# A change to a kernel

A Trainium2 kernel in Tile for eight cores. Each change is traced through the code before it is run; then its result is given, and at the end why.

## The inputs

From the reference program:

~~~python
D_MODEL = 1024
BATCH = 1
SEQ = 1024
DEPTH = 1
HGRN_EXPAND = 128
HGRN_HEADS = D_MODEL // HGRN_EXPAND
HGRN_DK = HGRN_EXPAND
HGRN_DV = D_MODEL // HGRN_HEADS
HGRN_K_WIDTH = HGRN_HEADS * HGRN_DK
HGRN_V_WIDTH = HGRN_HEADS * HGRN_DV
CHUNK = 64
CONV_CH = D_MODEL
CONV_K = 31
D_FF = 2816
FFN_RESIDUAL = 0.5
N_MOD = 9
EPS = 1e-6
IN_SIZES = (HGRN_K_WIDTH, HGRN_K_WIDTH, HGRN_V_WIDTH, HGRN_V_WIDTH, 2 * CONV_CH, D_MODEL, D_MODEL)
IN_WIDTH = sum(IN_SIZES)
IN_SPLITS = tuple(int(s) for s in np.cumsum(IN_SIZES)[:-1])
kernel_name = "hybrid_hgrn2_conformer_macaron_adaln"
_drawn_inputs = setup_float32
def setup_float32(seed: int = 0) -> dict:
    key = jax.random.key(0)
    ks = jax.random.split(key, 24)
    D, L = D_MODEL, DEPTH
    nrm = lambda k, shape, fan_in: jax.random.normal(k, shape, jnp.float32) * (fan_in ** -0.5)
    gain = lambda k, shape: 1.0 + 0.02 * jax.random.normal(k, shape, jnp.float32)
    small = lambda k, shape: 0.02 * jax.random.normal(k, shape, jnp.float32)
    return {
        "x": jax.random.normal(ks[0], (BATCH, SEQ, D), jnp.float32),
        "c": jax.random.normal(ks[1], (BATCH, D), jnp.float32),
        "ada_w": nrm(ks[2], (L, D, N_MOD * D), D),
        "ada_b": small(ks[3], (L, N_MOD * D)),
        "norm_ffn1": gain(ks[4], (L, D)),
        "ffn1_w_in": nrm(ks[5], (L, D, 2 * D_FF), D),
        "ffn1_w_out": nrm(ks[6], (L, D_FF, D), D_FF),
        "norm_mix": gain(ks[7], (L, D)),
        "mix_w_in": nrm(ks[8], (L, D, IN_WIDTH), D),
        "hgrn_lb": 0.1 * jax.random.normal(ks[9], (L + 1, HGRN_K_WIDTH), jnp.float32),
        "hgrn_g": gain(ks[10], (L, HGRN_V_WIDTH)),
        "hgrn_w_o": nrm(ks[11], (L, HGRN_V_WIDTH, D), HGRN_V_WIDTH),
        "conv_w": nrm(ks[12], (L, CONV_K, CONV_CH), CONV_K),
        "conv_b": small(ks[13], (L, CONV_CH)),
        "conv_ln_g": gain(ks[14], (L, CONV_CH)),
        "conv_ln_b": small(ks[15], (L, CONV_CH)),
        "conv_w_o": nrm(ks[16], (L, CONV_CH, D), CONV_CH),
        "mix_w_out": nrm(ks[17], (L, D, D), D),
        "norm_ffn2": gain(ks[18], (L, D)),
        "ffn2_w_in": nrm(ks[19], (L, D, 2 * D_FF), D),
        "ffn2_w_out": nrm(ks[20], (L, D_FF, D), D_FF),
        "norm_final": gain(ks[21], (D,)),
    }
def setup_float32(seed=0):
    import zlib
    import numpy as np
    out = dict(_drawn_inputs(seed))
    spreads = {}
    factors = {'norm_ffn1': 6.824,
     'norm_mix': 7.402,
     'hgrn_lb': 8.0,
     'hgrn_g': 24.258,
     'conv_b': 64.0,
     'conv_ln_g': 64.0,
     'conv_ln_b': 64.0,
     'norm_ffn2': 25.134,
     'norm_final': 7.779}
    for name, (base, spread) in spreads.items():
        noise = np.random.default_rng([zlib.crc32(name.encode()), seed]).standard_normal(out[name].shape)
        drawn = base * np.exp(spread * noise) if base else spread * noise
        out[name] = __import__('jax').numpy.asarray(drawn.astype(out[name].dtype))
    for name, factor in factors.items():
        out[name] = (out[name] * factor).astype(out[name].dtype)
    return out
def setup_inputs():
    return {k: jnp.asarray(v).astype(jnp.bfloat16) for k, v in setup_float32(0).items()}
~~~

## The kernel

This version passes the check below. Lines that stand in the diff are not repeated here, as marked.

~~~python
from concourse import mybir
from concourse.masks import make_identity
from concourse.replica_groups import get_cc_xor_peer_info
ACT = mybir.ActivationFunctionType
ALU = mybir.AluOpType
BF = mybir.dt.bfloat16
F32 = mybir.dt.float32
GROUPS = [list(range(8))]
P = 128
EPS = 1e-6
LB_FLOOR = 4.5e-5
CORES = ("core_a", "core_b", "hbm")
RING = 18
def input_shard_spec():
    return {
        "x": (None, ("core_a", "core_b"), None),
        "ffn1_w_out": (None, "hbm", None),
        "hgrn_lb": (None, CORES),
        "hgrn_g": (None, CORES),
        "conv_w": (None, None, CORES),
        "conv_b": (None, CORES),
    }
def kernel(tc, ins, outs):
    nc = tc.nc
    sync, act, dve, pool, pe = nc.sync, nc.scalar, nc.vector, nc.gpsimd, nc.tensor
    pid = sync.partition_id()
# ... lines 27 to 34 stand in the diff
        return i
    with (
        tc.sbuf_pool(name="const", bufs=1) as cp,
        tc.sbuf_pool(name="ring", bufs=RING) as rp,
        tc.sbuf_pool(name="work", bufs=1) as wp,
        tc.psum_pool(name="psum", bufs=1) as pp,
    ):
        def mm(name="mm"):
            return pp.tile([P, 512], F32, name=name, tag="mm", bufs=6)
        def tp(name="tp"):
            return pp.tile([P, 8, P], BF, name=name, tag="tp", bufs=2)
        def slot(shape, name):
            t = rp.tile([P, 2048], BF, name=name, tag="w")
            v = t[:]
            if len(shape) == 2:
# ... lines 50 to 73 stand in the diff
        pool.memset(ones128[:], 1.0 / 128)
        cmask = cp.tile([P, P], BF, name="cmask")
        pool.memset(cmask[:], 1.0)
        pool.affine_select(out=cmask[:], in_=cmask[:], compare_op=ALU.is_ge, fill=0.0, base=0,
                           pattern=[[1, P]], channel_multiplier=-1)
# ... lines 79 to 201 stand in the diff
        for c in range(11):
            for h in range(2):
                pe.matmul(po[h][:], lhsT=gT[:, c, 128:256], rhs=wo1[c][:, h * 512 : h * 512 + 512], start=(c == 0), stop=(c == 10))
        act.activation(part[:, 0:512], po[0][:], ACT.Copy)
        dve.tensor_copy(part[:, 512:1024], po[1][:])
        with tc.collective(replica_groups=GROUPS, shared_outs=[recv[:]], sems=1, stream="pair") as cc:
            for arm in tc.SwitchCoreId([mybir.EngineType.Pool], n=128):
                peer = get_cc_xor_peer_info(arm.logical, 1, node_id_4=arm.node_id_4)
                cc.remote_dma(recv[:], part[:], remote_sem=cc.sems[0], pid=peer.peer_pid,
# ... lines 211 to 262 stand in the diff
        dve.tensor_scalar(out=lbs[:, 4:5], in0=lbs[:, 1:2], scalar1=0.5, scalar2=0.5, op0=ALU.mult, op1=ALU.add)
        dve.tensor_scalar(out=lbs[:, 4:5], in0=lbs[:, 4:5], scalar1=LB_FLOOR, scalar2=None, op0=ALU.max)
        dve.tensor_add(lbs[:, 5:6], lbs[:, 4:5], lbs[:, 2:3])
# ... lines 266 to 276 stand in the diff
        for h in range(2):
            dve.scalar_tensor_tensor(out=upad[:, 32 + h * 512 : 32 + (h + 1) * 512], in0=H(tub, h), scalar=1.0, in1=proj("ua", h)[:], op0=ALU.add, op1=ALU.mult)
        vt = wp.tile([P, 8, P], BF, name="vt", tag="b2", bufs=15)
        for h in range(2):
            ps = mm("v")
# ... lines 282 to 301 stand in the diff
            d = wp.tile([P, 1024], F32, name=nm, tag="f4", bufs=8)
            dv = d[:].rearrange("p (n l) -> p n l", l=L)
            ref = bv[:, :, at : at + 1].to_broadcast([P, n, L])
            a0, a1_ = (ref, bv) if reverse else (bv, ref)
            dve.tensor_tensor(out=dv, in0=a0, in1=a1_, op=ALU.subtract)
            return d, dv
        eb = W("eb")
        act.activation(eb[:], b[:], ACT.Exp)
        dec = cp.tile([P, 8], F32, name="dec")
        act.activation(dec[:], b[:].rearrange("p (c l) -> p c l", l=P)[:, :, 127], ACT.Exp)
        qh = W("qh")
        dve.tensor_tensor(out=qh[:], in0=qs[:], in1=eb[:], op=ALU.mult)
        ds_, _ = rel(P, 127, "dS", reverse=True)
        ek = wp.tile([P, 1024], BF, name="ek", tag="b2", bufs=15)
        act.activation(ek[:], ds_[:], ACT.Exp)
        kh = W("kh")
        dve.tensor_tensor(out=kh[:], in0=kk[:], in1=ek[:], op=ALU.mult)
        dd, _ = rel(16, 7, "dD")
        eq = wp.tile([P, 1024], BF, name="eq", tag="b2", bufs=15)
        act.activation(eq[:], dd[:], ACT.Exp)
        q0 = W("q0")
        dve.tensor_tensor(out=q0[:], in0=qs[:], in1=eq[:], op=ALU.mult)
        ek0 = wp.tile([P, 1024], BF, name="ek0", tag="b2", bufs=15)
        act.activation(ek0[:], dd[:], ACT.Exp, scale=-1.0)
        k0 = W("k0")
        dve.tensor_tensor(out=k0[:], in0=kk[:], in1=ek0[:], op=ALU.mult)
        att = [mm("att"), mm("att")]
        A = lambda c: att[c // 4][:, (c % 4) * P : (c % 4 + 1) * P]
        for c in range(8):
            pe.matmul(A(c), lhsT=k0[:, c * P : (c + 1) * P], rhs=q0[:, c * P : (c + 1) * P], start=True, stop=True, skip_group_check=True)
        for L in (128, 64, 32):
            Hh = L // 2
            d, dv = rel(L, Hh - 1, f"d{L}")
            e = wp.tile([P, 1024], BF, name=f"e{L}", tag="b2", bufs=15)
            ev = e[:].rearrange("p (n l) -> p n l", l=L)
            act.activation(ev[:, :, Hh:], dv[:, :, Hh:], ACT.Exp)
            act.activation(ev[:, :, :Hh], dv[:, :, :Hh], ACT.Exp, scale=-1.0)
            x = wp.tile([P, 1024], BF, name=f"x{L}", tag="b2", bufs=15)
            xv = x[:].rearrange("p (n l) -> p n l", l=L)
            qv = qs[:].rearrange("p (n l) -> p n l", l=L)
            kv = kk[:].rearrange("p (n l) -> p n l", l=L)
            dve.tensor_tensor(out=xv[:, :, Hh:], in0=qv[:, :, Hh:], in1=ev[:, :, Hh:], op=ALU.mult)
            dve.tensor_tensor(out=xv[:, :, :Hh], in0=kv[:, :, :Hh], in1=ev[:, :, :Hh], op=ALU.mult)
            for c in range(8):
                for m in range(P // L):
                    s0 = m * L
                    base = c * P + s0
                    pe.matmul(A(c)[s0 : s0 + Hh, s0 + Hh : s0 + L], lhsT=x[:, base : base + Hh], rhs=x[:, base + Hh : base + L],
                              start=True, stop=True, skip_group_check=True)
        cm = cmask[:].bitcast(mybir.dt.uint16).unsqueeze(1).to_broadcast([P, 4, P])
        for h in range(2):
            dve.copy_predicated(attS[:, 4 * h : 4 * h + 4, :], cm, att[h][:].rearrange("p (c t) -> p c t", c=4))
        khp = tp("khp")
        for c in range(8):
            pe.transpose(khp[:, c, :], kh[:, c * P : (c + 1) * P], ident[:])
        khT = wp.tile([P, 8, P], BF, name="khT", tag="b2", bufs=15)
        act.activation(khT[:], khp[:], ACT.Copy)
        U = [mm("U"), mm("U")]
        for c in range(7):
            pe.matmul(U[c // 4][:, (c % 4) * P : (c % 4 + 1) * P], lhsT=khT[:, c, :], rhs=vt[:, c, :], start=True, stop=True)
        S = wp.tile([P, 8, P], F32, name="S", tag="f4", bufs=8)
        Sb = wp.tile([P, 8, P], BF, name="Sb", tag="b2", bufs=15)
        for c in range(1, 8):
            u = U[(c - 1) // 4][:, ((c - 1) % 4) * P : ((c - 1) % 4 + 1) * P]
            if c == 1:
                dve.tensor_copy(S[:, 1, :], u)
            else:
                dve.scalar_tensor_tensor(out=S[:, c, :], in0=S[:, c - 1, :], scalar=dec[:, c - 1 : c], in1=u, op0=ALU.mult, op1=ALU.add)
            if c in (3, 7):
                lo = 1 if c == 3 else 4
                pool.tensor_copy(Sb[:, lo : c + 1, :], S[:, lo : c + 1, :])
        oA = W("oA")
        for h in range(2):
            o = mm("o")
            for c in range(4 * h, 4 * h + 4):
                oc = o[:, (c % 4) * P : (c % 4 + 1) * P]
                pe.matmul(oc, lhsT=vt[:, c, :], rhs=attS[:, c, :], start=True, stop=(c == 0))
                if c:
                    pe.matmul(oc, lhsT=Sb[:, c, :], rhs=qh[:, c * P : (c + 1) * P], start=False, stop=True)
            sq = wp.tile([P, 512], BF, name="sq", tag="sq", bufs=2)
            act.activation(sq[:], o[:], ACT.Square)
            ms = mm("ms")
            pe.matmul(ms[:], lhsT=ones128[:], rhs=sq[:], start=True, stop=True)
            rt = wp.tile([P, 512], F32, name="rt", tag="b2", bufs=15)
            act.activation(rt[:], ms[:], ACT.Ln, bias=epst[:])
            act.activation(rt[:], rt[:], ACT.Exp, scale=-0.5)
            dve.tensor_tensor(out=rt[:], in0=rt[:], in1=o[:], op=ALU.mult)
            dve.tensor_tensor(out=H(oA, h), in0=rt[:], in1=H(og, h), op=ALU.mult)
        oall = wp.tile([P, 8, P], BF, name="oall")
# ... lines 391 to 408 stand in the diff
        for c in range(8):
            for h in range(2):
                pe.matmul(ya[h][:], lhsT=oall[:, c, :], rhs=who[c][:, h * 512 : h * 512 + 512], start=(c == 0), stop=(c == 7))
        mg = W("mg", F32, "ta")
        for h in range(2):
            dve.scalar_tensor_tensor(out=H(mg, h), in0=H(tg, h), scalar=1.0, in1=ya[h][:], op0=ALU.add, op1=ALU.mult)
        mu = mm("mu")
        for c in range(8):
            pe.matmul(mu[:, 0:P], lhsT=ones[:], rhs=yall[:, c, :], start=(c == 0), stop=(c == 7))
        yz = wp.tile([P, 8, P], F32, name="yz", tag="f4", bufs=8)
        dve.tensor_tensor(out=yz[:], in0=yall[:], in1=mu[:, 0:P].unsqueeze(1).to_broadcast([P, 8, P]), op=ALU.subtract)
        ysq = wp.tile([P, 8, P], BF, name="ysq", tag="b2", bufs=15)
        act.activation(ysq[:], yz[:], ACT.Square)
        va = mm("va")
        for c in range(8):
            pe.matmul(va[:, 0:P], lhsT=ones[:], rhs=ysq[:, c, :], start=(c == 0), stop=(c == 7))
        lr = cp.tile([P, P], F32, name="lr")
        act.activation(lr[:], va[:, 0:P], ACT.Ln, bias=epst[:])
        act.activation(lr[:], lr[:], ACT.Exp, scale=-0.5)
        dve.tensor_tensor(out=yz[:], in0=yz[:], in1=lr[:].unsqueeze(1).to_broadcast([P, 8, P]), op=ALU.mult)
        ys = wp.tile([P, 8, P], BF, name="ys", tag="b2", bufs=15)
        for c in range(8):
            act.activation(ys[:, c, :], yz[:, c, :], ACT.Silu, bias=lnb[:, c : c + 1], scale=lng[:, c : c + 1])
        yb = [mm("yb"), mm("yb")]
        for c in range(8):
            for h in range(2):
                pe.matmul(yb[h][:], lhsT=ys[:, c, :], rhs=wco[c][:, h * 512 : h * 512 + 512], start=(c == 0), stop=(c == 7))
        mb = W("mb", F32, "tb")
        mgb = W("mgb")
        for h in range(2):
            dve.scalar_tensor_tensor(out=H(mb, h), in0=tg[:, 1024 + h * 512 : 1536 + h * 512], scalar=1.0, in1=yb[h][:], op0=ALU.add, op1=ALU.mult)
            dve.tensor_tensor(out=H(mgb, h), in0=H(mb, h), in1=H(mg, h), op=ALU.add)
        mt = tp("mt")
        for k in range(8):
            pe.transpose(mt[:, k, :], mgb[:, k * P : (k + 1) * P], ident[:])
        mT = wp.tile([P, 8, P], BF, name="mT", tag="b2", bufs=15)
# ... lines 445 to 458 stand in the diff
        for g in range(6):
            fw = 512 if g < 5 else 256
            pss = []
            for s in range(2):
                sl = []
                kper = 2048 // fw
                for k0_ in range(0, 8, kper):
                    v = slot((kper, fw), f"w2_{g}_{s}_{k0_}")
                    lo = s * 2816 + g * 512
                    wdma(v, w2[0, k0_ * P : (k0_ + kper) * P, lo : lo + fw].rearrange("(k p) c -> p k c", p=P))
                    sl.append(v)
                ps = mm("f2")
                for k in range(8):
                    pe.matmul(ps[:, 0:fw], lhsT=h3[:, k, :], rhs=sl[k // kper][:, k % kper, :], start=(k == 0), stop=(k == 7))
                pss.append(ps)
            sa = wp.tile([P, 512], F32, name="sa2", tag="b2", bufs=15)
            act.activation(sa[:, 0:fw], pss[0][:, 0:fw], ACT.Silu)
            gg = wp.tile([P, 512], BF, name="gg2", tag="gg2", bufs=2)
            dve.tensor_tensor(out=gg[:, 0:fw], in0=sa[:, 0:fw], in1=pss[1][:, 0:fw], op=ALU.mult)
            t = tp("g2t")
            nf = fw // P
            for f in range(nf):
                pe.transpose(t[:, f, :], gg[:, f * P : (f + 1) * P], ident[:])
# ... lines 482 to 502 stand in the diff
~~~

## The check

Each version is built for the chip and then run in the instruction-level simulator with its race detector on. The run must end, and the outputs must be finite and agree with the reference within bounds. A version can fail by a data race, a semaphore race, a deadlock, NaN or inf, wrong values, a read of memory that it has not written, or a refusal by the build. The simulator fills memory that was never written with NaN and refuses most reads of bytes that still belong to an earlier tile. Tile gives a tile its slot at its first write; tiles of one tag take their slots in the order in which the code first writes them, while other ready work may be reordered; a deadlock over slots is found when the kernel is built.

## Change 1, to the kernel above

~~~diff
--- before.py
+++ after.py
@@ -27,8 +27,12 @@
     par = sync.snap(pid % 2)
     sync_dep = mybir.DependencyInfo(mybir.DependencyClass.Sync, mybir.DependencyReason.DATA)
     stream = []
-    def wdma(out, src):
+    def after(i, dep):
+        tc.add_manual_dep(i.ins, dep.ins.name, sync_dep, reason="keep the queue free for an exchange")
+    def wdma(out, src, gate=None):
         i = sync.dma_start(out=out, in_=src)
+        if gate is not None:
+            after(i, gate)
         stream.append(i)
         if len(stream) > 3:
             tc.add_manual_dep(i.ins, stream[-4].ins.name, sync_dep, reason="bounded weight queue")
@@ -50,24 +54,140 @@
                 return v.rearrange("p (a b) -> p a b", a=shape[0])
             return v.rearrange("p (a b c) -> p a b c", a=shape[0], b=shape[1])
         adaw = ins["ada_w"]
+        crow = cp.tile([16, P], BF, name="crow")
+        act.dma_start(out=crow[0:8, :], in_=ins["c"][0].rearrange("(k p) -> k p", p=P))
+        act.dma_start(out=crow[8:16, :], in_=ins["norm_ffn1"][0].rearrange("(k p) -> k p", p=P))
+        arow = cp.tile([72, P], BF, name="arow")
+        act.dma_start(out=arow[:], in_=ins["ada_b"][0].rearrange("(k p) -> k p", p=P))
         a1 = wp.tile([P, 8, 256], BF, name="a1", tag="f4", bufs=8)
         sync.dma_start(out=a1[:], in_=adaw[0, :, _ds(pid * 256, 256)].rearrange("(k p) c -> p k c", p=P))
-        prow = cp.tile([83, P], BF, name="prow")
-        act.dma_start(out=prow[0:8, :], in_=ins["c"][0].rearrange("(k p) -> k p", p=P))
         xt = cp.tile([P, 2, 1024], BF, name="xt")
         sync.dma_start(out=xt[:, 0, :], in_=ins["x"][0, _ds(par * P, P), :])
         sync.dma_start(out=xt[:, 1, :], in_=ins["x"][0, _ds(P - par * P, P), :])
-        for n, key in enumerate(("norm_ffn1", "norm_mix", "norm_ffn2", "conv_ln_g", "conv_ln_b")):
-            act.dma_start(out=prow[8 + 8 * n : 16 + 8 * n, :], in_=ins[key][0].rearrange("(k p) -> k p", p=P))
-        act.dma_start(out=prow[48:49, :], in_=ins["hgrn_g"][:, :])
-        act.dma_start(out=prow[49:50, :], in_=ins["conv_b"][:, :])
-        act.dma_start(out=prow[50:52, :], in_=ins["hgrn_lb"][:, :])
-        act.dma_start(out=prow[52:83, :], in_=ins["conv_w"][0])
-        arow = cp.tile([72, P], BF, name="arow")
-        act.dma_start(out=arow[:], in_=ins["ada_b"][0].rearrange("(k p) -> k p", p=P))
-        gfin = cp.tile([P, 1024], BF, name="gfin")
+        epst = cp.tile([P, 1], F32, name="epst")
+        dve.memset(epst[:], EPS)
+        warm = cp.tile([P, 1], F32, name="warm")
+        act.activation(warm[:], epst[:], ACT.Silu)
         ident = cp.tile([P, P], BF, name="ident")
         make_identity(nc, ident[:])
+        mhalf = cp.tile([P, 2], F32, name="mhalf")
+        pool.memset(mhalf[:], -0.5)
+        cs32 = cp.tile([P, 8], F32, name="cs32")
+        cs = cp.tile([P, 8, 2], BF, name="cs")
+        cps = tp("cps")
+        pe.transpose(cps[:, 0, 0:16], crow[:], ident[0:16, 0:16])
+        act.activation(cs32[:], cps[:, 0, 0:8], ACT.Silu)
+        dve.tensor_copy(cs[:, :, 0], cs32[:])
+        dve.tensor_sub(cs[:, :, 1], cs32[:], cs[:, :, 0])
+        nf1_ = cp.tile([P, 8], F32, name="nf1")
+        dve.tensor_copy(nf1_[:], cps[:, 0, 8:16])
+        nf1 = nf1_[:]
+        adab = cp.tile([P, 72], F32, name="adab")
+        aps = tp("aps")
+        pe.transpose(aps[:, 0, 0:72], arow[:], ident[0:72, 0:72])
+        dve.tensor_copy(adab[:], aps[:, 0, 0:72])
+        modT = cp.tile([P, 72], F32, name="modT")
+        modb = cp.tile([P, 72], BF, name="modb")
+        modl = cp.tile([P, 72], BF, name="modl")
+        def modulation(wt, n, base, nm):
+            ps = mm("modps")
+            for i in range(n):
+                for k in range(8):
+                    pe.matmul(ps[:, 2 * i : 2 * i + 2], lhsT=wt[:, k, i * P : (i + 1) * P], rhs=cs[:, k, :],
+                              start=(k == 0), stop=(k == 7))
+            mine = cp.tile([P, n], F32, name=nm + "mine")
+            last = dve.tensor_reduce(out=mine[:], in_=ps[:, 0 : 2 * n].rearrange("p (n t) -> p n t", t=2), op=ALU.add, axis=mybir.AxisListType.X)
+            every = cp.tile([P, 8, n], F32, name=nm + "every")
+            with tc.collective(replica_groups=GROUPS, shared_outs=[every[:]], sems=1) as cc:
+                inc = cc.remote_dma_broadcast_einops(every[:], mine[:], remote_sem=cc.sems[0], repeat="R p f -> S p R f")
+                cc.wait_inc(cc.sems[0], inc, acquire=[every[:]])
+            w = 8 * n
+            dve.tensor_add(modT[:, base : base + w], every[:].rearrange("p r f -> p (r f)"), adab[:, base : base + w])
+            return last
+        m1_sent = modulation(a1, 2, 0, "m1")
+        def scale_of(j, g, nm):
+            a = cp.tile([P, 8], F32, name=nm)
+            dve.scalar_tensor_tensor(out=a[:], in0=modT[:, 8 * j : 8 * j + 8], scalar=1.0, in1=g, op0=ALU.add, op1=ALU.mult)
+            return a
+        def square_sum(xin, acc):
+            junk = wp.tile([P, 1024], BF, name="junk", tag="b2", bufs=15)
+            act.activation(junk[:, 0 : xin.shape[-1]], xin, ACT.Square, scale=1.0 / 32, accum_out=acc)
+        def rms_halves(halves, nm):
+            ss = cp.tile([P, 2], F32, name=nm + "ss")
+            for i, hv in enumerate(halves):
+                square_sum(hv, ss[:, i : i + 1])
+            rs = cp.tile([P, 1], F32, name=nm + "rs")
+            pool.tensor_scalar(out=rs[:], in0=ss[:, 0:1], scalar1=ss[:, 1:2], scalar2=EPS, op0=ALU.add, op1=ALU.add)
+            pool.tensor_tensor(out=rs[:], in0=rs[:], in1=mhalf[:, 0:1], op=ALU.pow)
+            return rs[:]
+        def to_hT(xin, rs, a, j_sh, out, nm):
+            xn = wp.tile([P, 1024], BF, name="xn", tag="b2", bufs=15)
+            for h in range(2):
+                dve.tensor_scalar(out=xn[:, h * 512 : h * 512 + 512], in0=xin[:, h * 512 : h * 512 + 512], scalar1=rs, scalar2=None, op0=ALU.mult)
+            t = tp("hT" + nm)
+            for k in range(8):
+                pe.transpose(t[:, k, :], xn[:, k * P : (k + 1) * P], ident[:])
+            for k in range(8):
+                sh = modT[:, 8 * j_sh + k : 8 * j_sh + k + 1]
+                if k % 2:
+                    act.activation(out(k), t[:, k, :], ACT.Identity, bias=sh, scale=a[:, k : k + 1])
+                else:
+                    dve.tensor_scalar(out=out(k), in0=t[:, k, :], scalar1=a[:, k : k + 1], scalar2=sh, op0=ALU.mult, op1=ALU.add)
+        ssx = cp.tile([P, 2], F32, name="ssx")
+        for i in range(2):
+            square_sum(xt[:, i, :], ssx[:, i : i + 1])
+        pool.tensor_scalar(out=ssx[:], in0=ssx[:], scalar1=EPS, scalar2=None, op0=ALU.add)
+        rsx = cp.tile([P, 2], F32, name="rsx")
+        pool.tensor_tensor(out=rsx[:], in0=ssx[:], in1=mhalf[:], op=ALU.pow)
+        rs_x = [rsx[:, i : i + 1] for i in range(2)]
+        A1 = scale_of(1, nf1, "A1")
+        h1 = wp.tile([P, 8, 256], BF, name="h1", tag="f4", bufs=8)
+        for i in range(2):
+            to_hT(xt[:, i, :], rs_x[i], A1, 0, lambda k, i=i: h1[:, k, i * P : (i + 1) * P], f"1{i}")
+        prow = cp.tile([67, P], BF, name="prow")
+        prm = cp.tile([P, 67], F32, name="prm")
+        gfin = cp.tile([P, 1024], BF, name="gfin")
+        def late_params():
+            for n, key in enumerate(("norm_mix", "norm_ffn2", "conv_ln_g", "conv_ln_b")):
+                sync.dma_start(out=prow[8 * n : 8 + 8 * n, :], in_=ins[key][0].rearrange("(k p) -> k p", p=P))
+            sync.dma_start(out=prow[32:33, :], in_=ins["hgrn_g"][:, :])
+            sync.dma_start(out=prow[33:34, :], in_=ins["conv_b"][:, :])
+            sync.dma_start(out=prow[34:36, :], in_=ins["hgrn_lb"][:, :])
+            sync.dma_start(out=prow[36:67, :], in_=ins["conv_w"][0])
+        w1 = ins["ffn1_w_in"]
+        gT = wp.tile([P, 11, 256], BF, name="gT", tag="gT")
+        a2 = wp.tile([P, 8, 896], BF, name="a2", tag="big")
+        for g in range(6):
+            fw = 256 if g < 5 else 128
+            sl = []
+            for s in range(2):
+                t = rp.tile([P, 2048], BF, name=f"w1_{g}_{s}", tag="w")
+                v = t[:, 0 : 8 * fw].rearrange("p (k c) -> p k c", k=8)
+                wdma(v, w1[0, :, _ds(par * 1408 + (s * 2816 + g * 256), fw)].rearrange("(k p) c -> p k c", p=P),
+                     gate=m1_sent if (g, s) == (0, 1) else None)
+                sl.append(v)
+            if g == 0:
+                late_params()
+            if g == 3:
+                wdma(a2[:], adaw[0, :, _ds(pid * 896 + 2048, 896)].rearrange("(k p) c -> p k c", p=P))
+            for f in range(fw // P):
+                ps = mm("f1")
+                for s in range(2):
+                    for k in range(8):
+                        pe.matmul(ps[:, s * 256 : s * 256 + 256], lhsT=sl[s][:, k, f * P : (f + 1) * P], rhs=h1[:, k, :],
+                                  start=(k == 0), stop=(k == 7))
+                sa = wp.tile([P, 256], F32, name="sa", tag="sa", bufs=3)
+                act.activation(sa[:], ps[:, 0:256], ACT.Silu)
+                dve.tensor_tensor(out=gT[:, 2 * g + f, :], in0=sa[:], in1=ps[:, 256:512], op=ALU.mult)
+            if g == 3:
+                modulation(a2, 7, 16, "m2")
+                dve.tensor_copy(modb[:], modT[:])
+                dve.tensor_sub(modl[:], modT[:], modb[:])
+        pps = tp("pps")
+        pe.transpose(pps[:, 0, 0:67], prow[:], ident[0:67, 0:67])
+        dve.tensor_copy(prm[:], pps[:, 0, 0:67])
+        nmix, nf2, lng, lnb = (prm[:, 8 * n : 8 + 8 * n] for n in range(4))
+        hg, cb = prm[:, 32:33], prm[:, 33:34]
         ones = cp.tile([P, P], BF, name="ones")
         pool.memset(ones[:], 1.0 / 1024)
         ones128 = cp.tile([P, P], BF, name="ones128")
@@ -79,123 +199,54 @@
         smask = cp.tile([P, 8, P], F32, name="smask")
         pool.memset(smask[:], 1.0)
         pool.memset(smask[:, :, 0:1], 0.0)
-        epst = cp.tile([P, 1], F32, name="epst")
-        pool.memset(epst[:], EPS)
-        mhalf = cp.tile([P, 1], F32, name="mhalf")
-        pool.memset(mhalf[:], -0.5)
         attS = cp.tile([P, 8, P], BF, name="attS")
         pool.memset(attS[:], 0.0)
         upad = cp.tile([P, 32 + 1024], BF, name="upad")
         pool.memset(upad[:, 0:32], 0.0)
-        prm = cp.tile([P, 83], F32, name="prm")
-        cs = cp.tile([P, 8], BF, name="cs")
-        cps = tp("cps")
-        pe.transpose(cps[:, 0, 0:8], prow[0:8, :], ident[0:8, 0:8])
-        act.activation(cs[:], cps[:, 0, 0:8], ACT.Silu)
-        pps = tp("pps")
-        pe.transpose(pps[:, 0, 0:83], prow[:, :], ident[0:83, 0:83])
-        dve.tensor_copy(prm[:], pps[:, 0, 0:83])
-        adab = cp.tile([P, 72], F32, name="adab")
-        aps = tp("aps")
-        pe.transpose(aps[:, 0, 0:72], arow[:], ident[0:72, 0:72])
-        dve.tensor_copy(adab[:], aps[:, 0, 0:72])
-        nf1, nmix, nf2, lng, lnb = (prm[:, 8 + 8 * n : 16 + 8 * n] for n in range(5))
-        hg, cb = prm[:, 48:49], prm[:, 49:50]
-        modT = cp.tile([P, 72], F32, name="modT")
-        modb = cp.tile([P, 72], BF, name="modb")
-        def modulation(wt, n, base, nm):
-            ps = mm("modps")
-            for i in range(n):
-                for k in range(8):
-                    pe.matmul(ps[:, i : i + 1], lhsT=wt[:, k, i * P : (i + 1) * P], rhs=cs[:, k : k + 1],
-                              start=(k == 0), stop=(k == 7))
-            mine = cp.tile([P, n], F32, name=nm + "mine")
-            dve.tensor_copy(mine[:], ps[:, 0:n])
-            every = cp.tile([P, 8, n], F32, name=nm + "every")
-            with tc.collective(replica_groups=GROUPS, shared_outs=[every[:]], sems=1) as cc:
-                inc = cc.remote_dma_broadcast_einops(every[:], mine[:], remote_sem=cc.sems[0], repeat="R p f -> S p R f")
-                cc.wait_inc(cc.sems[0], inc, acquire=[every[:]])
-            w = 8 * n
-            dve.tensor_add(modT[:, base : base + w], every[:].rearrange("p r f -> p (r f)"), adab[:, base : base + w])
-        modulation(a1, 2, 0, "m1")
-        def scale_of(j, g, nm):
-            a = cp.tile([P, 8], F32, name=nm)
-            dve.scalar_tensor_tensor(out=a[:], in0=modT[:, 8 * j : 8 * j + 8], scalar=1.0, in1=g, op0=ALU.add, op1=ALU.mult)
-            return a
-        def rms_rows(xin, nm):
-            junk = wp.tile([P, 1024], BF, name="junk", tag="b2", bufs=15)
-            ss = cp.tile([P, 1], F32, name=nm + "ss")
-            act.activation(junk[:], xin, ACT.Square, scale=1.0 / 32, accum_out=ss[:])
-            rs = cp.tile([P, 1], F32, name=nm + "rs")
-            pool.tensor_scalar(out=ss[:], in0=ss[:], scalar1=EPS, scalar2=None, op0=ALU.add)
-            pool.tensor_tensor(out=rs[:], in0=ss[:], in1=mhalf[:], op=ALU.pow)
-            return rs
-        def to_hT(xin, rs, a, j_sh, out, nm):
-            xn = wp.tile([P, 1024], BF, name="xn", tag="b2", bufs=15)
-            dve.tensor_scalar(out=xn[:], in0=xin, scalar1=rs[:], scalar2=None, op0=ALU.mult)
-            t = tp("hT" + nm)
-            for k in range(8):
-                pe.transpose(t[:, k, :], xn[:, k * P : (k + 1) * P], ident[:])
-            for k in range(8):
-                sh = modT[:, 8 * j_sh + k : 8 * j_sh + k + 1]
-                if k % 2:
-                    act.activation(out(k), t[:, k, :], ACT.Identity, bias=sh, scale=a[:, k : k + 1])
-                else:
-                    dve.tensor_scalar(out=out(k), in0=t[:, k, :], scalar1=a[:, k : k + 1], scalar2=sh, op0=ALU.mult, op1=ALU.add)
-        rs_x = [rms_rows(xt[:, i, :], f"x{i}") for i in range(2)]
-        A1 = scale_of(1, nf1, "A1")
-        h1 = wp.tile([P, 8, 256], BF, name="h1", tag="f4", bufs=8)
-        for i in range(2):
-            to_hT(xt[:, i, :], rs_x[i], A1, 0, lambda k, i=i: h1[:, k, i * P : (i + 1) * P], f"1{i}")
-        w1 = ins["ffn1_w_in"]
-        gT = wp.tile([P, 11, 256], BF, name="gT", tag="gT")
-        a2 = wp.tile([P, 8, 896], BF, name="a2", tag="big")
-        for g in range(6):
-            fw = 256 if g < 5 else 128
-            sl = []
-            for s in range(2):
-                t = rp.tile([P, 2048], BF, name=f"w1_{g}_{s}", tag="w")
-                v = t[:, 0 : 8 * fw].rearrange("p (k c) -> p k c", k=8)
-                wdma(v, w1[0, :, _ds(par * 1408 + (s * 2816 + g * 256), fw)].rearrange("(k p) c -> p k c", p=P))
-                sl.append(v)
-            if g == 1:
-                wdma(a2[:], adaw[0, :, _ds(pid * 896 + 2048, 896)].rearrange("(k p) c -> p k c", p=P))
-            for f in range(fw // P):
-                ps = mm("f1")
-                for s in range(2):
-                    for k in range(8):
-                        pe.matmul(ps[:, s * 256 : s * 256 + 256], lhsT=sl[s][:, k, f * P : (f + 1) * P], rhs=h1[:, k, :],
-                                  start=(k == 0), stop=(k == 7))
-                sa = wp.tile([P, 256], F32, name="sa", tag="sa", bufs=3)
-                act.activation(sa[:], ps[:, 0:256], ACT.Silu)
-                dve.tensor_tensor(out=gT[:, 2 * g + f, :], in0=sa[:], in1=ps[:, 256:512], op=ALU.mult)
-        modulation(a2, 7, 16, "m2")
-        dve.tensor_copy(modb[:], modT[:])
+        cd = wp.tile([P, 31, P], BF, name="cd")
+        wh = cp.tile([P, 31], F32, name="wh")
+        dve.tensor_scalar(out=wh[:], in0=prm[:, 36:67], scalar1=0.5, scalar2=None, op0=ALU.mult)
         def gate_rows(j, scale, nm):
             g = cp.tile([P, 1024], BF, name=nm)
             for h in range(2):
                 ps = mm(nm)
                 for k in range(4):
                     q = 8 * j + 4 * h + k
-                    pe.matmul(ps[:, k * P : (k + 1) * P], lhsT=modb[:, q : q + 1].to_broadcast([P, P]), rhs=ident[:], start=True, stop=True)
+                    for n, part_ in enumerate((modb, modl)):
+                        pe.matmul(ps[:, k * P : (k + 1) * P], lhsT=part_[:, q : q + 1].to_broadcast([P, P]), rhs=ident[:], start=(n == 0), stop=(n == 1))
                 dve.tensor_scalar(out=g[:, h * 512 : (h + 1) * 512], in0=ps[:], scalar1=scale, scalar2=None, op0=ALU.mult)
             return g
         gr1 = gate_rows(2, 0.5, "gr1")
-        gr2 = gate_rows(5, 0.5, "gr2")
-        gr3 = gate_rows(8, 0.5, "gr3")
-        def scaled_out_weights(src, nchunk, gate, nm):
+        def scaled_out_weights(src, nchunk, gate, nm, wait=None):
             res = []
             for c in range(0, nchunk, 2):
                 n = min(2, nchunk - c)
                 t = rp.tile([P, 2048], BF, name=f"{nm}{c}", tag="w")
                 v = t[:, 0 : n * 1024].rearrange("p (a b) -> p a b", a=n)
-                wdma(v, src[c * P : (c + n) * P, :].rearrange("(a p) b -> p a b", p=P))
+                wdma(v, src[c * P : (c + n) * P, :].rearrange("(a p) b -> p a b", p=P), gate=wait if c == 0 else None)
                 for a in range(n):
                     if gate is not None:
                         dve.tensor_tensor(out=v[:, a, :], in0=v[:, a, :], in1=gate[:], op=ALU.mult)
                     res.append(v[:, a, :])
             return res
         wo1 = scaled_out_weights(ins["ffn1_w_out"][0], 11, gr1, "wo1")
+        for j in range(31):
+            dve.tensor_scalar(out=cd[:, j, :], in0=ident[:], scalar1=wh[:, j : j + 1], scalar2=None, op0=ALU.mult)
+        wm = ins["mix_w_in"]
+        wgs = []
+        for c in range(4):
+            for kh in range(2):
+                v = slot((4, 512), f"wg{c}{kh}")
+                wdma(v, wm[0, kh * 512 : (kh + 1) * 512, 6144 + c * 512 : 6656 + c * 512].rearrange("(k p) c -> p k c", p=P))
+                wgs.append(v)
+        sync.dma_start(out=gfin[:], in_=ins["norm_final"][:].unsqueeze(0).to_broadcast([P, 1024]))
+        wmix = {}
+        for pair in (("f", "q"), ("i", "ub"), ("ua", "og")):
+            v = slot((2, 8, P), "wm" + pair[0])
+            for n, key in enumerate(pair):
+                off = {"q": 0, "f": 1024, "i": 2048, "og": 3072, "ua": 4096, "ub": 5120}[key]
+                wdma(v[:, n], wm[0, :, _ds(pid * P + off, P)].rearrange("(k p) c -> p k c", p=P))
+                wmix[key] = v[:, n]
         part = wp.tile([P, 1024], BF, name="part", tag="b2", bufs=15)
         recv = wp.tile([P, 1024], BF, name="recv", tag="b2", bufs=15)
         po = [mm("po1"), mm("po1")]
@@ -211,52 +262,42 @@
                               routing_id=peer.peer_routing_id, dma_engine_mask=peer.peer_dma_mask)
             cc.wait_inc(cc.sems[0], 16, acquire=[recv[:]])
         po = [mm("po2"), mm("po2")]
-        for c in range(11):
-            for h in range(2):
-                pe.matmul(po[h][:], lhsT=gT[:, c, 0:128], rhs=wo1[c][:, h * 512 : h * 512 + 512], start=(c == 0), stop=False)
-        for h in range(2):
-            pe.matmul(po[h][:], lhsT=ident[:], rhs=xt[:, 0, h * 512 : h * 512 + 512], start=False, stop=True)
+        for h in range(2):
+            pe.matmul(po[h][:], lhsT=ident[:], rhs=xt[:, 0, h * 512 : h * 512 + 512], start=True, stop=False)
+            for c in range(11):
+                pe.matmul(po[h][:], lhsT=gT[:, c, 0:128], rhs=wo1[c][:, h * 512 : h * 512 + 512], start=False, stop=(c == 10))
         x1 = wp.tile([P, 1024], F32, name="x1", tag="f4", bufs=8)
         for h in range(2):
             dve.tensor_tensor(out=x1[:, h * 512 : h * 512 + 512], in0=po[h][:], in1=recv[:, h * 512 : h * 512 + 512], op=ALU.add)
         A2 = scale_of(4, nmix, "A2")
         A3 = scale_of(7, nf2, "A3")
         h2 = wp.tile([P, 8, P], BF, name="h2", tag="b2", bufs=15)
-        rs1 = rms_rows(x1[:], "r1")
+        rs1 = rms_halves([x1[:, 0:512], x1[:, 512:1024]], "r1")
         to_hT(x1[:], rs1, A2, 3, lambda k: h2[:, k, :], "2")
         hall = wp.tile([P, 8, 8, P], BF, name="hall", tag="big")
         with tc.collective(replica_groups=GROUPS, shared_outs=[hall[:]], sems=1) as cc:
             inc = cc.remote_dma_broadcast_einops(hall[:], h2[:], remote_sem=cc.sems[0], repeat="R p k t -> S p R k t")
             cc.wait_inc(cc.sems[0], inc, acquire=[hall[:]])
-        wm = ins["mix_w_in"]
-        wmix = {}
-        for pair in (("f", "q"), ("i", "ub"), ("ua", "og")):
-            v = slot((2, 8, P), "wm" + pair[0])
-            for n, key in enumerate(pair):
-                off = {"q": 0, "f": 1024, "i": 2048, "og": 3072, "ua": 4096, "ub": 5120}[key]
-                wdma(v[:, n], wm[0, :, _ds(pid * P + off, P)].rearrange("(k p) c -> p k c", p=P))
-                wmix[key] = v[:, n]
         tg = wp.tile([P, 2048], BF, name="tg", tag="f4", bufs=8)
         for c in range(4):
-            sl = []
-            for kh in range(2):
-                v = slot((4, 512), f"wg{c}{kh}")
-                wdma(v, wm[0, kh * 512 : (kh + 1) * 512, 6144 + c * 512 : 6656 + c * 512].rearrange("(k p) c -> p k c", p=P))
-                sl.append(v)
+            sl = wgs[2 * c : 2 * c + 2]
             ps = mm("gg")
             for k in range(8):
                 pe.matmul(ps[:], lhsT=h2[:, k, :], rhs=sl[k // 4][:, k % 4, :], start=(k == 0), stop=(k == 7))
             act.activation(tg[:, c * 512 : (c + 1) * 512], ps[:], ACT.Tanh, scale=0.5)
+        gr2 = gate_rows(5, 0.5, "gr2")
+        gr3 = gate_rows(8, 0.5, "gr3")
         def proj(key, h):
             ps = mm("pj" + key)
             for k in range(8):
-                pe.matmul(ps[:], lhsT=wmix[key][:, k, :], rhs=hall[:, 4 * h : 4 * h + 4, k, :], start=(k == 0), stop=(k == 7))
+                first_proj.append(pe.matmul(ps[:], lhsT=wmix[key][:, k, :], rhs=hall[:, 4 * h : 4 * h + 4, k, :], start=(k == 0), stop=(k == 7)))
             return ps
+        first_proj = []
         def W(name, dt=BF, tag=None):
             return wp.tile([P, 1024], dt, name=name, tag="b2" if dt == BF else "f4", bufs=15 if dt == BF else 8)
         H = lambda t, h: t[:, h * 512 : (h + 1) * 512]
         lbs = cp.tile([P, 8], F32, name="lbs")
-        dve.tensor_sub(lbs[:, 0:1], prm[:, 50:51], prm[:, 51:52])
+        dve.tensor_sub(lbs[:, 0:1], prm[:, 34:35], prm[:, 35:36])
         act.activation(lbs[:, 1:2], lbs[:, 0:1], ACT.Tanh, scale=0.5)
         dve.tensor_scalar(out=lbs[:, 2:3], in0=lbs[:, 1:2], scalar1=-0.25, scalar2=0.25, op0=ALU.mult, op1=ALU.add)
         dve.tensor_scalar(out=lbs[:, 3:4], in0=lbs[:, 2:3], scalar1=-1.0, scalar2=None, op0=ALU.mult)
@@ -266,11 +307,20 @@
         th = W("th", F32, "ta")
         for h in range(2):
             act.activation(H(th, h), proj("f", h)[:], ACT.Tanh, scale=0.5)
-        qs = W("qs")
-        for h in range(2):
-            act.activation(H(qs, h), proj("q", h)[:], ACT.Silu)
+        lf = W("lf", F32, "tb")
+        act.activation(lf[:], th[:], ACT.Ln, scale=lbs[:, 2:3], bias=lbs[:, 5:6])
         kk = W("kk")
         dve.tensor_scalar(out=kk[:], in0=th[:], scalar1=lbs[:, 3:4], scalar2=lbs[:, 2:3], op0=ALU.mult, op1=ALU.add)
+        b = W("b", F32)
+        dve.tensor_tensor_scan(out=b[:], data0=smask[:].rearrange("p a b -> p (a b)"), data1=lf[:], initial=0.0, op0=ALU.mult, op1=ALU.add)
+        def gated(key, out):
+            for h in range(2):
+                ps = proj(key, h)
+                t = wp.tile([P, 512], F32, name="tg" + key, tag="b2", bufs=15)
+                act.activation(t[:], ps[:], ACT.Tanh, scale=0.5)
+                dve.scalar_tensor_tensor(out=H(out, h), in0=t[:], scalar=1.0, in1=ps[:], op0=ALU.add, op1=ALU.mult)
+        qs = W("qs")
+        gated("q", qs)
         tub = W("tub")
         for h in range(2):
             act.activation(H(tub, h), proj("ub", h)[:], ACT.Tanh, scale=0.5)
@@ -282,20 +332,10 @@
             for c in range(4):
                 for k in range(8):
                     pe.matmul(ps[:, c * P : (c + 1) * P], lhsT=hall[:, 4 * h + c, k, :], rhs=wmix["i"][:, k, :], start=(k == 0), stop=(k == 7))
-            act.activation(vt[:, 4 * h : 4 * h + 4, :], ps[:].rearrange("p (c d) -> p c d", c=4), ACT.Copy, scale=float(P) ** -0.5)
+            act.activation(vt[:, 4 * h : 4 * h + 4, :], ps[:].rearrange("p (c d) -> p c d", c=4), ACT.Copy, scale=0.5 * float(P) ** -0.5)
         og = W("og")
-        for h in range(2):
-            act.activation(H(og, h), proj("og", h)[:], ACT.Silu)
-        dve.tensor_scalar(out=og[:], in0=og[:], scalar1=hg, scalar2=None, op0=ALU.mult)
-        cd = wp.tile([P, 31, P], BF, name="cd")
-        wh = cp.tile([P, 31], F32, name="wh")
-        dve.tensor_scalar(out=wh[:], in0=prm[:, 52:83], scalar1=0.5, scalar2=None, op0=ALU.mult)
-        for j in range(31):
-            pool.tensor_scalar(out=cd[:, j, :], in0=ident[:], scalar1=wh[:, j : j + 1], scalar2=None, op0=ALU.mult)
-        lf = W("lf", F32, "tb")
-        act.activation(lf[:], th[:], ACT.Ln, scale=lbs[:, 2:3], bias=lbs[:, 5:6])
-        b = W("b", F32)
-        dve.tensor_tensor_scan(out=b[:], data0=smask[:].rearrange("p a b -> p (a b)"), data1=lf[:], initial=0.0, op0=ALU.mult, op1=ALU.add)
+        gated("og", og)
+        dve.tensor_scalar(out=og[:], in0=og[:], scalar1=hg, scalar2=0.5, op0=ALU.mult, op1=ALU.mult)
         def rel(L, at, nm, reverse=False):
             n = 1024 // L
             bv = b[:].rearrange("p (n l) -> p n l", l=L)
@@ -391,18 +431,18 @@
         oAv = oA[:].rearrange("p (s t) -> p s t", s=8)
         yc = W("yc")
         for h in range(2):
-            ps = mm("cv")
+            ps = pp.tile([P, 512], F32, name="cv", tag="tp", bufs=2)
             for j in range(31):
                 pe.matmul(ps[:], lhsT=cd[:, j, :], rhs=upad[:, 2 + j + 512 * h : 514 + j + 512 * h], start=(j == 0), stop=(j == 30))
             act.activation(H(yc, h), ps[:], ACT.Identity, bias=cb)
         yall = wp.tile([P, 8, P], BF, name="yall")
-        def a2a(dst, src):
-            with tc.collective(replica_groups=GROUPS, shared_outs=[dst[:]], sems=1) as cc:
+        def a2a(dst, src, stream_=None):
+            with tc.collective(replica_groups=GROUPS, shared_outs=[dst[:]], sems=1, stream=stream_) as cc:
                 inc = cc.remote_dma_broadcast_einops(dst[:], src, remote_sem=cc.sems[0], rearrange="R p S f -> S p R f")
                 cc.wait_inc(cc.sems[0], inc, acquire=[dst[:]])
         a2a(oall, oAv)
-        a2a(yall, yc[:].rearrange("p (s t) -> p s t", s=8))
-        who = scaled_out_weights(ins["hgrn_w_o"][0], 8, None, "who")
+        a2a(yall, yc[:].rearrange("p (s t) -> p s t", s=8), "conv")
+        who = scaled_out_weights(ins["hgrn_w_o"][0], 8, None, "who", wait=first_proj[0])
         wco = scaled_out_weights(ins["conv_w_o"][0], 8, None, "wco")
         wmo = scaled_out_weights(ins["mix_w_out"][0], 8, gr2, "wmo")
         ya = [mm("ya"), mm("ya")]
@@ -445,14 +485,14 @@
         dve.tensor_copy(mT[:, 0:4, :], mt[:, 0:4, :])
         act.activation(mT[:, 4:8, :], mt[:, 4:8, :], ACT.Copy)
         pm = [mm("pm"), mm("pm")]
-        for c in range(8):
-            for h in range(2):
+        for h in range(2):
+            for c in range(8):
                 pe.matmul(pm[h][:], lhsT=mT[:, c, :], rhs=wmo[c][:, h * 512 : h * 512 + 512], start=(c == 0), stop=(c == 7))
         x2 = W("x2", F32, "h14")
         for h in range(2):
             dve.tensor_tensor(out=H(x2, h), in0=pm[h][:], in1=H(x1, h), op=ALU.add)
         h3 = wp.tile([P, 8, P], BF, name="h3", tag="b2", bufs=15)
-        rs2 = rms_rows(x2[:], "r2")
+        rs2 = rms_halves([H(x2, 0), H(x2, 1)], "r2")
         to_hT(x2[:], rs2, A3, 6, lambda k: h3[:, k, :], "3")
         w2 = ins["ffn2_w_in"]
         g2T = wp.tile([P, 22, P], BF, name="g2T", tag="gT")
@@ -482,21 +522,34 @@
             act.activation(g2T[:, 4 * g : 4 * g + nf, :], t[:, 0:nf, :], ACT.Copy)
         wo2 = scaled_out_weights(ins["ffn2_w_out"][0], 22, gr3, "wo2")
         po = [mm("po3"), mm("po3")]
-        for c in range(22):
-            for h in range(2):
+        for h in range(2):
+            for c in range(22):
                 pe.matmul(po[h][:], lhsT=g2T[:, c, :], rhs=wo2[c][:, h * 512 : h * 512 + 512], start=(c == 0), stop=(c == 21))
         x3 = W("x3", F32, "tS")
         for h in range(2):
             dve.tensor_tensor(out=H(x3, h), in0=po[h][:], in1=H(x2, h), op=ALU.add)
-        rs3 = rms_rows(x3[:], "r3")
-        act.dma_start(out=gfin[:], in_=ins["norm_final"][:].unsqueeze(0).to_broadcast([P, 1024]))
-        xo = W("xo", BF, "recv")
-        dve.scalar_tensor_tensor(out=xo[:], in0=x3[:], scalar=rs3[:], in1=gfin[:], op0=ALU.mult, op1=ALU.mult)
+        rs3 = rms_halves([H(x3, 0), H(x3, 1)], "r3")
+        xg = W("xg", F32)
+        xo = W("xo", BF)
+        for h in range(2):
+            dve.tensor_tensor(out=H(xg, h), in0=H(x3, h), in1=H(gfin, h), op=ALU.mult)
+        dve.tensor_scalar(out=H(xo, 0), in0=H(xg, 0), scalar1=rs3, scalar2=None, op0=ALU.mult)
+        act.activation(H(xo, 1), H(xg, 1), ACT.Copy, scale=rs3)
         xall = wp.tile([P, 8, 1024], BF, name="xall", tag="big")
-        with tc.collective(replica_groups=GROUPS, shared_outs=[xall[:]], sems=1) as cc:
-            inc = cc.remote_dma_broadcast_einops(xall[:], xo[:], remote_sem=cc.sems[0], repeat="R p f -> S p R f")
-            cc.wait_inc(cc.sems[0], inc, acquire=[xall[:]])
-        sync.dma_start(out=outs[0][0].rearrange("(r p) d -> p r d", p=P), in_=xall[:])
+        for r in range(1, 8):
+            pool.memset(xall[:, r, :], 0.0)
+        with tc.collective(replica_groups=GROUPS, shared_outs=[xall[:]], sems=1, stream="out") as cc:
+            for arm in tc.SwitchCoreId([mybir.EngineType.Pool], n=128):
+                rank = arm.logical % 8
+                if rank == 0:
+                    cc.wait_entry_barrier(synchronizes=[xall[:]])
+                    cc.wait_inc(cc.sems[0], 16 * 7, acquire=[xall[:]])
+                else:
+                    root = get_cc_xor_peer_info(arm.logical, rank, node_id_4=arm.node_id_4)
+                    cc.remote_dma(xall[:, rank, :], xo[:], remote_sem=cc.sems[0], pid=root.peer_pid,
+                                  routing_id=root.peer_routing_id, dma_engine_mask=root.peer_dma_mask)
+        act.dma_start(out=outs[0][0, 0:P, :], in_=xo[:])
+        sync.dma_start(out=outs[0][0, P:1024, :].rearrange("(r p) d -> p r d", p=P), in_=xall[:, 1:8, :])
 def _ds(start, size):
     import concourse.bass as bass
     return bass.ds(start, size)
~~~

### Trace

1. Inventory in diff order.
- `wdma` gains `gate`, and `after` adds a Sync edge.
- The prologue splits parameters into `crow` [16,128], `arow` and a late `prow` [67,128]. `cs` becomes [P,8,2], a high and a low part. `modulation` gains a reduce and returns it. `m2` moves into trip g=3.
- `rms_rows` becomes `square_sum`/`rms_halves`.
- `cd` moves ahead and to the Vector engine. `gate_rows` adds `modl`.
- `wgs`, `gfin` and `wmix` are loaded before the pair exchange.
- The `po2`, `pm` and `po3` loops are reordered.
- `lf` and `b` move up. `gated` replaces Silu for q and og, and `vt` is halved.
- `cv` takes tag "tp", `yall` gets stream "conv", and `who` is gated.
- The final all-gather becomes a gather to rank 0 on stream "out".

2. Parameter rows. `prow` rows are 8n for four keys (0 to 31), 32 hgrn_g, 33 conv_b, 34:36 hgrn_lb and 36:67 conv_w: 67 rows, all written. The readers agree: `nmix, nf2, lng, lnb` over range(4), `hg` 32, `cb` 33, `lbs` from 34 and 35, `wh` from `prm[:, 36:67]`. `nf1` comes from `cps[:, 0, 8:16]`, the rows of `crow[8:16, :]`. `prm` is first read for `wh`, after the `pps` copy. No stale name remains.

3. Modulation. Each i runs 8 matmuls into columns 2i and 2i+1 of one bank. The next i's start clears written-bits of the whole bank; does that spoil group i? It is finished by then, and only bits are cleared, as the Trainium skill says of PSUM, so its data stays. The reduce over t sums high and low parts to [P,n]. For m1, `every` is [P,8,2], 16 columns; for m2, 8*7=56 columns at base 16, ending at 72. `modb` and `modl` read all 72 columns after both.

4. Gate of `w1_0_1`. It waits for the m1 reduce, which needs `a1`, `crow`, `cs` and the PE. `a1` and `xt` precede it on the sync queue, and `crow` is on the scalar queue. The m1 matmuls precede every f1 matmul in code. The edge points backwards, so it makes no cycle. `a2` is queued after `w1_3_1`, and m2's matmuls follow f1 of g=3; g=4 then proceeds. The bounded edge `stream[-4]` also points backwards.

5. Ring of 18. w1 takes 12 and wo1 takes 6: exactly 18. `wgs` (8 tiles) takes slots of w1_0 to w1_3, freed by f1 matmuls that need none of the new tiles. `wmix` takes 3 more: 29 tiles so far. `who` tile 0 takes the last w1 slot; the rest of `who`, `wco` and `wmo` (11) need wo1 slots, freed by po2, or wgs slots, freed by the `tg` matmuls. All of those precede them in code. `who` waits for `first_proj[0]`, the first f matmul, whose weights are earlier in the stream. For po3 with h outermost, 11 tiles of wo2 stay live together; 18 holds them. No wait reaches forward.

6. Tags f4 and b2. The f4 order is a1, h1, x1, tg, th, lf, b, dS: eight, and dD can reuse a1's or h1's slot. The `tg`+key temporaries are [P,512] F32, 2048 bytes, equal to a b2 slot. At e32 the long-lived b2 tiles are kk, qs, vt, og, qh and kh, plus e/x pairs, below 15.

7. PSUM. "mm" 6 plus "tp" 2 fills 8 banks. `cv` [P,512] F32 is 2048 bytes, the same as [P,8,P] BF. Its two tiles sit between `khp`, evacuated to `khT`, and `mt`, so they find free slots. In po2 the identity matmul carries start=True and c=10 carries stop, one group per bank. In `gate_rows` each 128-column piece closes (n=0, n=1) before the next start.

8. Arithmetic of `gated`. (1+tanh(x/2))·x equals 2·silu(x). q therefore doubles in `attS` and in `qh`; `vt` carries 0.5, which also reaches `U`, `S` and `Sb`, so both terms of `o` keep their value. `og` takes `scalar2=0.5`. `rms_halves` sums two half-sums scaled by (1/32)², giving the mean over 1024, then adds EPS. For `lf`, `lbs` 2 and 5 are written ahead of it, and the scan reads `lf` after.

9. Operands. `pool.tensor_scalar` takes a [P,1] SBUF pointer and an immediate, all in SBUF. `act.activation(H(xo, 1), ..., ACT.Copy, scale=rs3)` passes a pointer scale; the Trainium skill lists scale as an immediate or a per-partition pointer. Whether the builder restricts it for Copy is not printed.

10. Space: ring 73728, f4 32768, b2 30720, big 16384, cd 7936 and the rest leave roughly 10 KB of about 208 KiB. Growth is a few hundred bytes.

11. Final gather. Rank r from 1 to 7 writes `xall[:, rank, :]` at peer logical XOR r, which is rank 0 of its group. Each adds 16 to the root's semaphore, and root waits 112 = 16*7. Can a remote row land before root's memset or while `hall` still owns "big"? The memsets come first and `shared_outs=[xall[:]]` ties readiness to them. The root arm, which sends nothing, has `cc.wait_entry_barrier(synchronizes=[xall[:]])`; the senders use the same `remote_dma` form as the pair exchange. The root's store of slots 1:8 follows the acquire. Slot 0 is never read, and rows 0:128 come from `xo`.

12. Output on ranks 1 to 7. Slots 1:8 there hold memset zeros, so those cores store finite rows that are not the result, with their own `xo` in rows 0:128. If the check compared every core's copy, values would be wrong. The printed lines do not say which copy is compared; the gather to rank 0 is coherent only if rank 0's is. The memset leaves no unwritten read.

13. Streams. oall and yall use different destinations and semaphores; moving yall to "conv" removes only mutual ordering, and each consumer acquires its own tile.

14. Weighing. Slots, gates, row indices and scale factors all close. The riskiest new access is the remote write into root's `xall`, closed by the shared-output readiness and `cc.wait_inc(cc.sems[0], 16 * 7, acquire=[xall[:]])`. The remaining doubt is which core's output is compared, with wrong values as the alternative. The forecast is a pass.

Verdict before the run: it passes the check (chance of passing: 75 in 100).

### Result

The version deadlocked.

~~~text
concourse.bass_interp.DeadlockException: Deadlock detected!
 Core 0 deadlocked waiting for Sem107 (collective_6_88), sem=80 is_ge 112 in instruction I-5455
 Core 0 deadlocked waiting for Sem97 (barrier_Pool_Activation_PE_DVE_SP_release), sem=0 is_ge 1 in instruction I-4011
~~~

## Trying a fix

Core 0 is the only core listed. Its Sem107 (collective_6_88) stands at 80 where 112 is asked. Sem97, a barrier release still at 0, likely only follows from that. The 112 is `16 * 7` in the root arm of the final gather, which step 11 accepted. It assumes that each `remote_dma` posts 16, as the distance-1 pair exchange does. Here `rank` runs from 1 to 7 and `dma_engine_mask=root.peer_dma_mask` differs by peer. The Trainium skill gives a chip two dies of four cores and ties the links to the DMA engine chosen. Likely ranks 1 to 3 post 16 each and ranks 4 to 7 post 8 each: 48 + 32 = 80. No sender is listed as blocked. The repair must announce that sum; the pair exchange keeps 16.

~~~diff
--- before.py
+++ after.py
@@ -544,5 +544,5 @@
                 if rank == 0:
                     cc.wait_entry_barrier(synchronizes=[xall[:]])
-                    cc.wait_inc(cc.sems[0], 16 * 7, acquire=[xall[:]])
+                    cc.wait_inc(cc.sems[0], 16 * 3 + 8 * 4, acquire=[xall[:]])
                 else:
                     root = get_cc_xor_peer_info(arm.logical, rank, node_id_4=arm.node_id_4)
~~~

Core 0 would then wait for 80, the value the semaphore reached, and the acquire still holds its store until all seven sends have landed. The split into 48 and 32 is inferred. Five sends of 16, with two going elsewhere, give 80 as well; then two slots keep the memset zeros and the values are wrong. A race or wrong values hidden by the deadlock may also show. The full set of arrivals is the likelier reading. Chance of passing: 66 in 100.

The patched version passed the check.

The pass confirms that 80 is the whole gain of the root's semaphore; the patched version was not run on a chip. It does not show the split into 48 and 32, which stays inferred, since only the sum is tested. The patch cures the fault and gives up neither the gather nor an overlap. The constant holds only while the peers' masks keep that sum. No other printed line needs mending.

## Why change 1 failed

The Trainium skill's DMA page gives the rule: each participating engine's last descriptor makes one +1 write to the semaphore, while an ordinary local copy with a completion increment of 16 always totals 16. That a masked remote send posts only what its engines post is inferred from the count of 80; the printed lines do not show the masks. Before the change, the einops broadcast returned its own `inc`, and the pair exchange used one distance, for which 16 is right. A chip would likely hang as well, since a threshold above the increments sent never passes.

The trace in hindsight. Step 11 went wrong: "Each adds 16 to the root's semaphore, and root waits 112 = 16*7." The 16 was carried over from the pair exchange, which covers XOR distance 1 and shows nothing about distances 2 to 7. The printed `dma_engine_mask=root.peer_dma_mask` is fetched anew for each `rank`, so a constant needed seven mask counts behind it.

Step 14 then named the faulty line as one that closes the riskiest access. That the root waits is also loose: the declaration holds nothing, and the store and the kernel end wait.

Step 10's "roughly 10 KB" is given without its sum: the listed items total 161536 bytes, and the rest is not itemised; no run contradicts it. The doubt of step 12, over which core's output is compared, stands alike in the patched version, which passes.

To carry over. When a gather by masked remote DMAs announces one total, add up what each sender's own send posts under its engine mask for that peer, instead of multiplying by the 16 that held for one peer distance.
